# Reordered prologue of the attention trunk: modulation phases split by token half, with later adaLN pieces and the second half of the x tiles rescheduled

A Trainium2 kernel in raw Bass, reviewed for correctness before it was run.

## The reference

~~~python
import math
import jax, jax.numpy as jnp
from jax import lax
import numpy as np
D_MODEL = 1024
BATCH = 1
SEQ = 1024
DEPTH = 2
CHUNK = 64
Q_BLOCK = 128
N_MIXERS = 2
BRANCH_WIDTH = D_MODEL
IN_WIDTH = 4 * BRANCH_WIDTH
SB_HEADS = 16
SB_HEAD_DIM = BRANCH_WIDTH // SB_HEADS
DIFF_HEADS = 8
DIFF_HEAD_DIM = BRANCH_WIDTH // (2 * DIFF_HEADS)
N_DIFF_LAYERS = DEPTH // N_MIXERS
ALIBI_MAX_EXP = 8.0
RMS_EPS = 1e-6
NEG_INF = -1e30
kernel_name = "hybrid_stickbreak_diffattn_adaln_trunk"
def rms_norm(x, g):
    xf = x.astype(jnp.float32)
    y = xf * lax.rsqrt(jnp.mean(xf * xf, axis=-1, keepdims=True) + RMS_EPS)
    return (y * g.astype(jnp.float32)).astype(x.dtype)
def split_query_blocks(t):
    s, e = t.shape[-2], t.shape[-1]
    t = t.reshape(t.shape[:-2] + (s // Q_BLOCK, Q_BLOCK, e))
    return jnp.moveaxis(t, -3, 0)
def merge_query_blocks(t):
    nb, b, h, q, e = t.shape
    t = jnp.moveaxis(t, 0, 2).reshape(b, h, nb * q, e)
    return t.transpose(0, 2, 1, 3).reshape(b, nb * q, h * e)
def alibi_slopes(n_heads):
    exps = jnp.arange(1, n_heads + 1, dtype=jnp.float32) * (ALIBI_MAX_EXP / n_heads)
    return jnp.exp2(-exps)
def stick_breaking_attention(qkv):
    b, s, _ = qkv.shape
    q, k, v = jnp.split(qkv, 3, axis=-1)
    heads = lambda t: t.reshape(b, s, SB_HEADS, SB_HEAD_DIM).transpose(0, 2, 1, 3)
    q, k, v = heads(q), heads(k), heads(v)
    key_pos = jnp.arange(s)
    scale = SB_HEAD_DIM ** -0.5
    def block(args):
        qb, blk = args
        q_pos = blk * Q_BLOCK + jnp.arange(Q_BLOCK)
        strict = key_pos[None, :] < q_pos[:, None]
        logits = jnp.einsum('bhqd,bhsd->bhqs', qb, k).astype(jnp.float32) * scale
        log_beta = jax.nn.log_sigmoid(logits)
        log_keep = jnp.where(strict, log_beta - logits, 0.0)
        between = lax.cumsum(log_keep, axis=3, reverse=True) - log_keep
        weights = jnp.where(strict, jnp.exp(log_beta + between), 0.0)
        return jnp.einsum('bhqs,bhsd->bhqd', weights.astype(v.dtype), v)
    out = lax.map(block, (split_query_blocks(q), jnp.arange(s // Q_BLOCK)))
    return merge_query_blocks(out)
def diff_attention(qkv, lam, g_sub, lam_init):
    b, s, _ = qkv.shape
    q, k, v = jnp.split(qkv, 3, axis=-1)
    qk_heads = lambda t: t.reshape(b, s, DIFF_HEADS, 2, DIFF_HEAD_DIM).transpose(3, 0, 2, 1, 4)
    q, k = qk_heads(q), qk_heads(k)
    v = v.reshape(b, s, DIFF_HEADS, 2 * DIFF_HEAD_DIM).transpose(0, 2, 1, 3)
    lamf = lam.astype(jnp.float32)
    lam_full = jnp.exp(jnp.sum(lamf[0] * lamf[1])) - jnp.exp(jnp.sum(lamf[2] * lamf[3])) + lam_init
    slopes = alibi_slopes(DIFF_HEADS)
    key_pos = jnp.arange(s)
    key_chunk = key_pos // CHUNK
    scale = DIFF_HEAD_DIM ** -0.5
    def block(args):
        qb, blk = args
        q_pos = blk * Q_BLOCK + jnp.arange(Q_BLOCK)
        visible = key_chunk[None, :] <= (q_pos // CHUNK)[:, None]
        dist = jnp.abs(q_pos[:, None] - key_pos[None, :]).astype(jnp.float32)
        bias = jnp.where(visible[None], -slopes[:, None, None] * dist[None], NEG_INF)
        logits = jnp.einsum('nbhqd,nbhsd->nbhqs', qb, k).astype(jnp.float32) * scale + bias[None, None]
        probs = jax.nn.softmax(logits, axis=-1)
        weights = probs[0] - lam_full * probs[1]
        return jnp.einsum('bhqs,bhse->bhqe', weights.astype(v.dtype), v)
    out = lax.map(block, (split_query_blocks(q), jnp.arange(s // Q_BLOCK)))
    out = merge_query_blocks(out).reshape(b, s, DIFF_HEADS, 2 * DIFF_HEAD_DIM)
    out = rms_norm(out, g_sub) * (1.0 - lam_init)
    return out.reshape(b, s, BRANCH_WIDTH)
def diff_lambda_init(layer_idx):
    return 0.8 - 0.6 * math.exp(-0.3 * layer_idx)
def setup_inputs(seed: int = 0) -> dict:
    key = jax.random.key(seed)
    ks = jax.random.split(key, 12)
    d = D_MODEL
    f = jnp.float32
    x = jax.random.normal(ks[0], (BATCH, SEQ, d), f)
    c = jax.random.normal(ks[1], (BATCH, d), f)
    w_ada = jax.random.normal(ks[2], (DEPTH, d, 3 * d), f) * (0.5 * d ** -0.5)
    b_ada = jax.random.normal(ks[3], (DEPTH, 3 * d), f) * 0.01
    g_pre = 1.0 + 0.1 * jax.random.normal(ks[4], (DEPTH, d), f)
    g_post = 1.0 + 0.1 * jax.random.normal(ks[5], (DEPTH, d), f)
    w_in = jax.random.normal(ks[6], (DEPTH, d, IN_WIDTH), f) * d ** -0.5
    w_out = jax.random.normal(ks[7], (DEPTH, BRANCH_WIDTH, d), f) * BRANCH_WIDTH ** -0.5
    diff_lambda = 0.1 * jax.random.normal(ks[8], (N_DIFF_LAYERS, 4, DIFF_HEAD_DIM), f)
    diff_subln = 1.0 + 0.1 * jax.random.normal(ks[9], (N_DIFF_LAYERS, 2 * DIFF_HEAD_DIM), f)
    return {"x": x, "c": c, "w_ada": w_ada, "b_ada": b_ada, "g_pre": g_pre, "g_post": g_post,
            "w_in": w_in, "w_out": w_out, "diff_lambda": diff_lambda, "diff_subln": diff_subln}
def reference(x, c, w_ada, b_ada, g_pre, g_post, w_in, w_out, diff_lambda, diff_subln):
    cond = jax.nn.silu(c)
    for i in range(DEPTH):
        ada = cond @ w_ada[i] + b_ada[i]
        shift, scale, gate = jnp.split(ada[:, None, :], 3, axis=-1)
        h = rms_norm(x, g_pre[i]) * (1.0 + scale) + shift
        u = h @ w_in[i]
        mix_in, z = u[..., :3 * BRANCH_WIDTH], u[..., 3 * BRANCH_WIDTH:]
        if i % N_MIXERS == 0:
            y = stick_breaking_attention(mix_in)
        else:
            j = i // N_MIXERS
            y = diff_attention(mix_in, diff_lambda[j], diff_subln[j], diff_lambda_init(i))
        y = (y * jax.nn.silu(z)) @ w_out[i]
        x = x + gate * rms_norm(y, g_post[i])
    return x
_drawn_inputs = setup_inputs
def setup_inputs(seed=0):
    import zlib
    import numpy as np
    out = dict(_drawn_inputs(seed))
    spreads = {}
    factors = {'b_ada': 3.234}
    for name, (base, spread) in spreads.items():
        noise = np.random.default_rng([zlib.crc32(name.encode()), seed]).standard_normal(out[name].shape)
        drawn = base * np.exp(spread * noise) if base else spread * noise
        out[name] = __import__('jax').numpy.asarray(drawn.astype(out[name].dtype))
    for name, factor in factors.items():
        out[name] = (out[name] * factor).astype(out[name].dtype)
    return out
~~~

## The kernel before

This version passed the check below.

Parts that the change does not touch are left out, as marked.

~~~python
import math
import concourse.bass as bass
from concourse import mybir
F32 = mybir.dt.float32
F32R = mybir.dt.float32r
BF16 = mybir.dt.bfloat16
I32 = mybir.dt.int32
ALU = mybir.AluOpType
ACT = mybir.ActivationFunctionType
AX = mybir.AxisListType
P = 128
D = 1024
S = 1024
KT = D // P
NT = S // P
HALF = 512
PAIRS = D // P
HD = 64
GW = 2 * P
NG = NT // 2
SCALE = HD ** -0.5
CHUNK = 64
EPS = 1e-6
NEG = -1e30
DEPTH = 2
CREDIT = 32
AHEAD = NT // 2
MULS = 3
GROUP = MULS * KT
KB = 1024
# ... lines 31 to 51 left out
def trunk(nc, x, c, w_ada, b_ada, g_pre, g_post, w_in, w_out, diff_lambda, diff_subln, out):
# ... lines 53 to 55 left out
    x1 = nc.dram_tensor("x_between", [S, D], F32, kind="Internal").ap()
    gate_rows = nc.dram_tensor("gate_rows", [DEPTH, D], F32, kind="Internal").ap()
    m = {}
    m["h_hi"] = sb("h_hi", [P, KT, S], F32R, 0)
    m["h_lo"] = sb("h_lo", [P, KT, S], F32R, 32)
    m["wo_hi"] = sb("wo_hi", [P, KT, D], F32R, 0)
# ... lines 62 to 107 left out
    m["pm"] = [nc.alloc_psum_tensor(f"bank{i}", [P, HALF], F32) for i in range(8)]
# ... lines 109 to 114 left out
    outp.append(OutProjection(nc, m, sb, 1, outp[0]))
    sems = {name: nc.alloc_semaphore("o_" + name) for name in (
        "gate_loaded", "squares", "summed", "mean_done", "root_done", "rstd_done", "scaled", "added", "next_squares",
        "next_mean", "next_root", "next_rstd", "next_scaled", "turned", "left_kept", "right_kept")}
    for name in ("x_loaded", "stored"):
        sems[name] = [nc.alloc_semaphore(f"o_{name}{slot}") for slot in range(2)]
    stick_breaking(nc, m, pro, proj[0], outp[0], w_out[0], w_ada, gate_rows)
    project_out(nc, m, sb, sems, 0, outp[0], x, x1, gate_rows, proj[1])
    differential(nc, m, proj[1], outp[1], w_out[1])
    project_out(nc, m, sb, sems, 1, outp[1], x1, out, gate_rows, None)
class Prologue:
    PIECE = 4 * P
    OPS = KT + 1
    LOW = KT // 2
    LINKS = 3 * 2 + 3
    T = ((0, 1), (6, 7), (0, 1), (6, 7), (6, 7), (4, 1), (6, 7), (4, 1))
    ACC = ((3, 4), (0, 1), (6, 7))
    ROWS = ((0, KT), (KT, 3 * KT * DEPTH), (7 * KT, KT * DEPTH), (9 * KT, KT * DEPTH), (11 * KT, 1))
    N_ROWS = 11 * KT + 1
    def __init__(self, nc, m, sb, proj, inputs):
        self.nc, self.m, self.proj, self.inputs = nc, m, proj, inputs
        self.xt = [sb(f"p_x{t}", [P, D], F32, (16 if t < 4 else 48) + 4 * (t % 4)) for t in range(NT)]
        self.junk = sb("p_junk", [P, D], F32, 112)
        self.acc = [[sb(f"p_acc{r}{e}", [P, self.PIECE], F32, 120 - 4 * r + 2 * e) for e in range(2)] for r in range(2)]
        self.ada_w = [sb(f"p_ada{i}", [P, KT, self.PIECE], F32, 128 + 16 * i) for i in range(4)]
        self.h32 = [sb(f"p_h32_{r}", [P, HALF], F32, 200 + 2 * r) for r in range(2)]
        v_hi, v_raw = sb("p_v_hi", [P, KT, P], F32R, 192), sb("p_v_raw", [P, KT, P], F32, 196)
        v_lo = sb("p_v_lo", [P, KT, P], F32R, 196)
        self.w_hi, self.w_raw, self.w_lo = m["w_hi"] + [v_hi], m["w_raw"] + [v_raw], m["w_lo"] + [v_lo]
        self.ada_row = sb("p_ada_row", [1, self.PIECE], F32, 124)
        self.lam_in = sb("p_lam_in", [P, 4, HD], F32, 126)
# ... lines 146 to 152 left out
        def sem(name):
            return nc.alloc_semaphore("p_" + name)
        self.loaded = [sem(f"x_loaded{t}") for t in range(NT)]
        self.ada_in = [[sem(f"ada_loaded{i}{h}") for h in range(2)] for i in range(4)]
        self.v_loaded, self.vec_in, self.lam_loaded = sem("v_loaded"), sem("vec_loaded"), sem("lam_loaded")
        self.zeroed, self.consts, self.vec_turned = sem("zeroed"), sem("consts"), sem("vec_turned")
        self.cond_sig_done, self.cond_done = sem("cond_sig_done"), sem("cond_done")
        self.squares, self.mean_done, self.root_done = sem("squares"), sem("mean_done"), sem("root_done")
        self.rstd_done, self.scaled, self.turned = sem("rstd_done"), sem("scaled"), sem("turned")
        self.left_kept, self.right_kept = sem("left_kept"), sem("right_kept")
        self.acc_done, self.row_done, self.row_kept = sem("acc_done"), sem("row_done"), sem("row_kept")
        self.cols_done, self.chain = sem("cols_done"), sem("vector_chain")
        self.lam_sum, self.lam_exp = sem("lam_sum"), sem("lam_exp")
        self.hi_done, self.full_done = sem("h_hi_done"), sem("h_full_done")
        self.even_done, self.odd_done = sem("h_lo_even_done"), sem("h_lo_odd_done")
        self.links = 0
    def units(self, phase):
        low, high = range(self.LOW), range(self.LOW, KT)
        return (([(k, 0) for k in low], [(k, 1) for k in low],
                 [(k, half) for k in high for half in range(2)])[phase], (0, self.LOW, 2 * self.LOW)[phase])
    def sync(self, sp):
        x, w_ada, w_in = self.inputs["x"], self.inputs["w_ada"], self.proj.w_in
        def tile(t):
            sp.dma_start(self.xt[t][:, :], x[t * P:(t + 1) * P, :]).then_inc(self.loaded[t], 16)
        def ada(i, h):
            at = (0, D, self.PIECE, D + self.PIECE)[i]
            ks = slice(h * self.LOW, (h + 1) * self.LOW)
            sp.dma_start(self.ada_w[i][:, ks, :], w_ada[0, h * HALF:(h + 1) * HALF, at:at + self.PIECE]
                         .rearrange("(k p) f -> p k f", p=P)).then_inc(self.ada_in[i][h], 16)
        def weights(kind, signal):
            sp.dma_start(self.w_raw[kind][:, :, :],
                         w_in[:, kind * D:kind * D + P].rearrange("(k p) f -> p k f", p=P)).then_inc(signal, 16)
        for t in range(4):
            tile(t)
        for h in range(2):
            ada(0, h)
        ada(1, 0)
        weights(0, self.proj.loaded[0])
        ada(1, 1)
        weights(1, self.proj.loaded[1])
        for t in range(4, NT):
            tile(t)
        weights(2, self.v_loaded)
        for i in range(2, 4):
            for h in range(2):
                ada(i, h)
    def gpsimd(self, pool):
        nc, m = self.nc, self.m
        nc.gpsimd.memset(m["ident"][:, :], 0.0).then_inc(self.zeroed, 1)
        nc.gpsimd.memset(m["mask_b"][:, :], 0.0).then_inc(self.zeroed, 1)
        nc.gpsimd.memset(m["ones"][:, :], 1.0).then_inc(self.zeroed, 1)
        nc.gpsimd.memset(m["ident_b"][:, :], 0.0).then_inc(self.zeroed, 1)
        nc.gpsimd.memset(m["eps"][:, :], EPS).then_inc(self.zeroed, 1)
        pool.wait_ge(self.zeroed, 5)
        for t in (m["ident"], m["ident_b"]):
            nc.gpsimd.affine_select(out=t[:, :], in_=t[:, :], compare_op=ALU.not_equal, fill=1.0, base=0,
                                    pattern=[[-1, P]], channel_multiplier=1).then_inc(self.consts, 1)
        nc.gpsimd.affine_select(out=m["mask_b"][:, :], in_=m["mask_b"][:, :], compare_op=ALU.is_gt, fill=NEG,
                                base=0, pattern=[[-1, P]], channel_multiplier=1).then_inc(self.consts, 1)
        def weights_lo(kind):
            pool.wait_ge(self.proj.hi_done, done(kind))
            nc.gpsimd.tensor_tensor(self.w_lo[kind][:, :, :], self.w_raw[kind][:, :, :],
                                    self.w_hi[kind][:, :, :].bitcast(F32), ALU.subtract).then_inc(self.proj.lo_done, 1)
        def h_lo(phase):
            units, first = self.units(phase)
            for n, (k, half) in enumerate(units, first):
                if n % 2:
# ... lines 220 to 222 left out
                    nc.gpsimd.tensor_tensor(m["h_lo"][:, k, cols], self.h32[1][:, :],
                                            m["h_hi"][:, k, cols].bitcast(F32), ALU.subtract).then_inc(self.odd_done, 1)
        weights_lo(0)
        weights_lo(1)
# ... lines 227 to 230 left out
    def scalar(self, act):
# ... lines 232 to 252 left out
        def keep_left(t):
            act.wait_ge(self.turned, t + 1)
            t4 = m["pm"][self.T[t][0]][:, :].rearrange("p (k t) -> p k t", t=P)
            nc.scalar.activation(m["y"][:, 0:4, t * P:(t + 1) * P], t4, ACT.Copy).then_inc(self.left_kept, 1)
        def weights_hi(kind, signal):
            act.wait_ge(signal, 16)
            nc.scalar.activation(self.w_hi[kind][:, :, :], self.w_raw[kind][:, :, :],
                                 ACT.Copy).then_inc(self.proj.hi_done, 1)
        def h_hi(phase):
            for k, half in self.units(phase)[0]:
                cols = slice(half * HALF, (half + 1) * HALF)
                nc.scalar.activation(m["h_hi"][:, k, cols], m["y"][:, k, cols], ACT.Identity,
                                     bias=m["add_col"][0][:, k:k + 1],
                                     scale=m["mul_col"][0][:, k:k + 1]).then_inc(self.hi_done, 1)
        for t in range(4):
            statistics(t)
            if t:
                keep_left(t - 1)
        keep_left(3)
        act.wait_ge(self.row_done, 1)
        nc.scalar.activation(self.ada_row[:, :], self.row[0:1, :], ACT.Copy).then_inc(self.row_kept, 1)
        weights_hi(0, self.proj.loaded[0])
        weights_hi(1, self.proj.loaded[1])
        act.wait_ge(self.left_kept, 4)
        act.wait_ge(self.right_kept, 4)
        act.wait_ge(self.chain, 3)
        h_hi(0)
        for t in range(4, NT):
            statistics(t)
            if t > 4:
                keep_left(t - 1)
        keep_left(NT - 1)
        act.wait_ge(self.left_kept, NT)
        act.wait_ge(self.right_kept, NT)
        h_hi(1)
        weights_hi(2, self.v_loaded)
        act.wait_ge(self.chain, 6)
        h_hi(2)
    def vector(self, dve):
        nc, m, st = self.nc, self.m, self.m["stat"]
        lam_init = 0.8 - 0.6 * math.exp(-0.3 * 1)
        def link(instruction):
            self.links += 1
            instruction.then_inc(self.chain, 1)
            dve.wait_ge(self.chain, self.links)
        def normalise(t):
            dve.wait_ge(self.squares, t + 1)
            nc.vector.tensor_scalar(st[:, 4 * t + 1:4 * t + 2], st[:, 4 * t:4 * t + 1], 1.0 / D, EPS,
                                    ALU.mult, ALU.add).then_inc(self.mean_done, 1)
            dve.wait_ge(self.root_done, t + 1)
            nc.vector.reciprocal(st[:, 4 * t + 3:4 * t + 4], st[:, 4 * t + 2:4 * t + 3]).then_inc(self.rstd_done, 1)
            dve.wait_ge(self.rstd_done, t + 1)
            nc.vector.tensor_scalar(self.xt[t][:, :], self.xt[t][:, :], st[:, 4 * t + 3:4 * t + 4], None,
                                    ALU.mult).then_inc(self.scaled, 1)
        def keep_right(t):
            dve.wait_ge(self.turned, t + 1)
            t4 = m["pm"][self.T[t][1]][:, :].rearrange("p (k t) -> p k t", t=P)
            nc.vector.tensor_copy(m["y"][:, 4:8, t * P:(t + 1) * P], t4).then_inc(self.right_kept, 1)
        def accumulate(i):
            n = i - 1
            acc, first = self.acc[n % 2], self.OPS * n
            if n == 2:
                dve.wait_ge(self.cols_done, 1)
            for k in range(KT):
                a, w, cond = acc[k % 2][:, :], self.ada_w[i][:, k, :], m["cond"][:, k:k + 1]
                if k % self.LOW == 0:
                    dve.wait_ge(self.ada_in[i][k // self.LOW], 16)
                if k < 2:
                    ins = nc.vector.tensor_scalar(a, w, cond, None, ALU.mult)
# ... lines 322 to 326 left out
            nc.vector.tensor_tensor(acc[0][:, :], acc[0][:, :], acc[1][:, :], ALU.add).then_inc(self.acc_done, 1)
        def columns(batch):
            ks = slice(batch * self.LOW, (batch + 1) * self.LOW)
            of_scale = slice(KT + batch * self.LOW, KT + (batch + 1) * self.LOW)
            dve.wait_ge(self.cols_done, 2 * batch + 1)
            link(nc.vector.tensor_tensor(m["add_col"][0][:, ks], self.cols[:, ks], m["ada_cols"][:, 0, ks], ALU.add))
            link(nc.vector.tensor_tensor(self.scale1[:, ks], self.cols[:, of_scale], m["ada_cols"][:, 0, of_scale],
                                         ALU.add))
            link(nc.vector.scalar_tensor_tensor(out=m["mul_col"][0][:, ks], in0=self.scale1[:, ks], scalar=1.0,
                                                in1=m["g_cols"][:, 0, ks], op0=ALU.add, op1=ALU.mult))
        def modulate(phase):
            units, first = self.units(phase)
            for n, (k, half) in enumerate(units, first):
                cols = slice(half * HALF, (half + 1) * HALF)
                h32 = self.h32[n % 2][:, :]
                if n >= 3 and n % 2:
                    dve.wait_ge(self.odd_done, n // 2)
                nc.vector.tensor_scalar(h32, m["y"][:, k, cols], m["mul_col"][0][:, k:k + 1],
                                        m["add_col"][0][:, k:k + 1], ALU.mult, ALU.add).then_inc(self.full_done, 1)
                if n % 2 == 0:
                    dve.wait_ge(self.full_done, n + 1)
                    dve.wait_ge(self.hi_done, n + 1)
                    nc.vector.tensor_tensor(m["h_lo"][:, k, cols], h32, m["h_hi"][:, k, cols].bitcast(F32),
                                            ALU.subtract).then_inc(self.even_done, 1)
                    dve.wait_ge(self.even_done, n // 2 + 1)
# ... lines 352 to 361 left out
        for j in range(2):
            nc.vector.tensor_tensor_reduce(out=self.lam_prod[:, j, :], in0=self.lam_in[:, 2 * j, :],
                                           in1=self.lam_in[:, 2 * j + 1, :], scale=1.0, scalar=0.0,
                                           op0=ALU.mult, op1=ALU.add,
                                           accum_out=self.lam_sums[:, j:j + 1]).then_inc(self.lam_sum, 1)
        for t in range(4):
            normalise(t)
            if t:
                keep_right(t - 1)
        keep_right(3)
        accumulate(1)
        columns(0)
        dve.wait_ge(self.left_kept, 4)
        dve.wait_ge(self.right_kept, 4)
        modulate(0)
        for t in range(4, NT):
            normalise(t)
            if t > 4:
                keep_right(t - 1)
        keep_right(NT - 1)
        dve.wait_ge(self.left_kept, NT)
        dve.wait_ge(self.right_kept, NT)
        modulate(1)
        accumulate(2)
        accumulate(3)
        columns(1)
        modulate(2)
        dve.wait_ge(self.lam_exp, 1)
        link(nc.vector.tensor_tensor(m["lam"][:, 0:1], self.lam_sums[:, 3:4], self.lam_sums[:, 2:3], ALU.subtract))
        link(nc.vector.tensor_scalar(m["lam"][:, 2:3], m["lam"][:, 0:1], -lam_init, None, ALU.add))
        link(nc.vector.tensor_scalar(m["lam"][:, 3:4], m["lam"][:, 1:2], 1.0 - lam_init, None, ALU.mult))
    def tensor(self, pe):
        nc, m = self.nc, self.m
        def turn(t):
            pe.wait_ge(self.scaled, t + 1)
            if t in (2, 3, 6, 7):
                pe.wait_ge(self.left_kept, t - 1)
                pe.wait_ge(self.right_kept, t - 1)
            for k in range(KT):
                mm = nc.tensor.transpose(m["pm"][self.T[t][k // 4]][:, k % 4 * P:(k % 4 + 1) * P],
                                         self.xt[t][:, k * P:(k + 1) * P], m["ident"][:, :])
            mm.then_inc(self.turned, 1)
        def columns(i):
            at = (0, KT, self.LOW, KT + self.LOW)[i]
            if i == 0:
                pe.wait_ge(self.row_kept, 1)
            else:
                pe.wait_ge(self.acc_done, self.OPS * i)
            for j in range(self.LOW):
                cols = slice(j * P, (j + 1) * P)
                if i == 0:
                    w, one = self.ada_row[0:1, cols], m["ones"][0:1, 0:1]
                else:
                    w, one = self.acc[(i - 1) % 2][0][:, cols], m["ones"][:, 0:1]
                mm = nc.tensor.matmul(self.cols[:, at + j:at + j + 1], w, one, start=True, stop=True)
            return mm
        def project(kind, phase):
            units, first = self.units(phase)
            for n, (k, half) in enumerate(units, first):
                pe.wait_ge(self.hi_done, n + 1)
                pe.wait_ge((self.even_done, self.odd_done)[n % 2], n // 2 + 1)
                for part in range(MULS):
                    w = (self.w_hi, self.w_hi, self.w_lo)[part][kind]
                    h = (m["h_hi"], m["h_lo"], m["h_hi"])[part]
                    mm = nc.tensor.matmul(m["pm"][self.ACC[kind][half]][:, :], w[:, k, :],
                                          h[:, k, half * HALF:(half + 1) * HALF],
                                          start=(k == 0 and part == 0), stop=(k == KT - 1 and part == MULS - 1))
                if k == KT - 1:
                    mm.then_inc(self.proj.group_done, 1)
        pe.wait_ge(self.consts, 3)
        pe.wait_ge(self.vec_in, 16 * len(self.ROWS))
        nc.tensor.transpose(self.vec_t[:, 0:self.N_ROWS], self.vec[0:self.N_ROWS, :],
                            m["ident"][0:self.N_ROWS, 0:self.N_ROWS]).then_inc(self.vec_turned, 1)
        for t in range(4):
            turn(t)
        pe.wait_ge(self.cond_done, 1)
        for k in range(KT):
            if k % self.LOW == 0:
                pe.wait_ge(self.ada_in[0][k // self.LOW], 16)
            mm = nc.tensor.matmul(self.row[0:1, :], m["cond"][:, k:k + 1], self.ada_w[0][:, k, :],
                                  start=(k == 0), stop=(k == KT - 1))
        mm.then_inc(self.row_done, 1)
        columns(0)
        columns(1).then_inc(self.cols_done, 1)
        for kind in range(2):
            pe.wait_ge(self.proj.lo_done, done(kind))
            if kind == 0:
                pe.wait_ge(self.left_kept, 4)
                pe.wait_ge(self.right_kept, 4)
            project(kind, 0)
        for t in range(4, NT):
            turn(t)
        pe.wait_ge(self.left_kept, NT)
        pe.wait_ge(self.right_kept, NT)
        for kind in range(2):
            project(kind, 1)
        pe.wait_ge(self.proj.lo_done, done(2))
        project(2, 0)
        project(2, 1)
        for i in range(2, 4):
            columns(i).then_inc(self.cols_done, 1)
        for kind in range(3):
            project(kind, 2)
class Modulation:
    def __init__(self, nc, m, layer, tag):
        self.nc, self.m, self.layer = nc, m, layer
        self.hi_done = nc.alloc_semaphore(f"{tag}_h_hi_done")
        self.full_done = nc.alloc_semaphore(f"{tag}_h_full_done")
        self.even_done = nc.alloc_semaphore(f"{tag}_h_lo_even_done")
        self.odd_done = nc.alloc_semaphore(f"{tag}_h_lo_odd_done")
    def columns(self, k):
        return self.m["mul_col"][self.layer][:, k:k + 1], self.m["add_col"][self.layer][:, k:k + 1]
    def scalar(self, act):
        for k in range(KT):
            mul, add = self.columns(k)
            self.nc.scalar.activation(self.m["h_hi"][:, k, :], self.m["y"][:, k, :], ACT.Identity, bias=add,
                                      scale=mul).then_inc(self.hi_done, 1)
    def vector(self, dve):
        for k in range(KT):
            mul, add = self.columns(k)
            h32 = self.m["h32"][k % 2][:, :]
            if k >= 3 and k % 2:
                dve.wait_ge(self.odd_done, k // 2)
            self.nc.vector.tensor_scalar(h32, self.m["y"][:, k, :], mul, add, ALU.mult,
                                         ALU.add).then_inc(self.full_done, 1)
            if k % 2 == 0:
                dve.wait_ge(self.full_done, k + 1)
                dve.wait_ge(self.hi_done, k + 1)
                self.nc.vector.tensor_tensor(self.m["h_lo"][:, k, :], h32, self.m["h_hi"][:, k, :].bitcast(F32),
                                             ALU.subtract).then_inc(self.even_done, 1)
                dve.wait_ge(self.even_done, k // 2 + 1)
    def gpsimd(self, pool):
        for k in range(1, KT, 2):
            pool.wait_ge(self.full_done, k + 1)
            pool.wait_ge(self.hi_done, k + 1)
            self.nc.gpsimd.tensor_tensor(self.m["h_lo"][:, k, :], self.m["h32"][1][:, :],
                                         self.m["h_hi"][:, k, :].bitcast(F32), ALU.subtract).then_inc(self.odd_done, 1)
    def ready(self, pe, k):
        pe.wait_ge(self.hi_done, k + 1)
        pe.wait_ge((self.even_done, self.odd_done)[k % 2], k // 2 + 1)
class Projection:
    def __init__(self, nc, m, w_in, tag):
        self.nc, self.m, self.w_in = nc, m, w_in
        self.bank = m["pm"][6:8]
        self.loaded = [nc.alloc_semaphore(f"{tag}_w_loaded{s}") for s in range(2)]
        self.hi_done = nc.alloc_semaphore(f"{tag}_w_hi_done")
        self.lo_done = nc.alloc_semaphore(f"{tag}_w_lo_done")
        self.group_done = nc.alloc_semaphore(f"{tag}_group_done")
        self.u_done = nc.alloc_semaphore(f"{tag}_u_done")
        self.sz_done = nc.alloc_semaphore(f"{tag}_sz_done")
# ... lines 512 to 526 left out
    def load(self, sp, pair, kind):
        s = kind % 2
        sp.wait_ge(self.group_done, done(8 * pair + 2 * (kind - 2) + 1))
        sp.dma_start(self.m["w_raw"][s][:, :, :],
                     self.w_in[:, bass.ds(kind * D + pair * P, P)].rearrange("(k p) f -> p k f", p=P)
                     ).then_inc(self.loaded[s], 16)
    def split_hi(self, act, pair, kind):
        s = kind % 2
        act.wait_ge(self.loaded[s], 32 * pair + 16 * (kind // 2) + 16 - (0 if s else self.unloaded))
        act.wait_ge(self.group_done, done(8 * pair + 2 * (kind - 2) + 1))
        self.nc.scalar.activation(self.m["w_hi"][s][:, :, :], self.m["w_raw"][s][:, :, :],
                                  ACT.Copy).then_inc(self.hi_done, 1)
# ... lines 539 to 543 left out
    def multiply(self, pe, pair, first, last, modulation=None):
        m, nc = self.m, self.nc
        for n in range(first, last):
            group, i = divmod(n, GROUP)
            kind, half = divmod(group, 2)
            k, part = divmod(i, MULS)
            if modulation and kind == 0:
                k, j = divmod(n, 2 * MULS)
                half, part = divmod(j, MULS)
                i = k * MULS + part
            s = kind % 2
            if i == 0:
# ... lines 556 to 560 left out
                else:
                    pe.wait_ge(self.u_done, done(6 * pair + 2 * (kind - 1) + half))
            if modulation and kind == 0 and part == 0:
                modulation.ready(pe, k)
            w = (m["w_hi"], m["w_hi"], m["w_lo"])[part][s]
            h = (m["h_hi"], m["h_lo"], m["h_hi"])[part]
            mm = nc.tensor.matmul(self.bank[half][:, :], w[:, k, :], h[:, k, half * HALF:(half + 1) * HALF],
                                  start=(i == 0), stop=(i == GROUP - 1))
            if i == GROUP - 1:
                mm.then_inc(self.group_done, 1)
    def keep(self, engine, pair, kind, half, pack, bank=None):
        if kind == 0:
            engine.wait_ge(pack.lo_done, done(4 * pair - 1))
            engine.wait_ge(pack.hi_done, done(6 * pair - 1))
            engine.wait_ge(pack.key_lo_done, done(2 * pair - 1))
        engine.wait_ge(self.group_done, done(8 * pair + 2 * kind + half))
        dst = (self.m["uq"], self.m["uk"], self.m["uv"])[kind][:, half * HALF:(half + 1) * HALF]
        bank = bank or self.bank[half]
# ... lines 579 to 583 left out
class Packing:
    def __init__(self, nc, m, tag):
        self.nc, self.m = nc, m
        self.hi_done = nc.alloc_semaphore(f"{tag}_pack_hi_done")
        self.lo_done = nc.alloc_semaphore(f"{tag}_pack_lo_done")
        self.key_lo_done = nc.alloc_semaphore(f"{tag}_key_lo_done")
# ... lines 590 to 617 left out
class OutProjection:
    def __init__(self, nc, m, sb, layer, before=None):
# ... lines 620 to 630 left out
        def sem(name):
            return nc.alloc_semaphore(f"o_{name}")
# ... lines 633 to 637 left out
    def load_weights(self, sp, w_out):
        for k in range(0, KT, 2):
            sp.dma_start(self.m["wo_raw"][:, k:k + 2, :], w_out[k * P:(k + 2) * P, :]
                         .rearrange("(k p) f -> p k f", p=P)).then_inc(self.weights_in[k // 2], 16)
    def weights_hi(self, act, k):
        act.wait_ge(self.weights_in[k // 2], 16 * self.layer + 16)
        self.nc.scalar.activation(self.m["wo_hi"][:, k, :], self.m["wo_raw"][:, k, :],
# ... lines 645 to 689 left out
def stick_breaking(nc, m, pro, proj, outp, w_out, w_ada, gate_rows):
    TILES = 2 * NT
    ORDER = [(t // 2 % 2, t // 4 * 2 + t % 2) for t in range(TILES)]
    CH = [len(widths(i)) for _, i in ORDER]
    CAT = [sum(CH[:t]) for t in range(TILES)]
    NCH = sum(CH)
    NB = NCH + 2
    LAG = 2
    STEPS = TILES + LAG + 1
    GROUPS = 2 * NG
    L, T, O = m["pm"][0:3], m["pm"][3:5], m["pm"][5]
    assert NCH % 3 == 0 and NB % 2 == 0
    RA = 3
    def ring(t):
        return t % RA
    EARLY = 3
    Z = shares(2 * GROUP, [1] * EARLY + [0] * (STEPS - EARLY))
    QK = shares(4 * GROUP, [0] * EARLY + [7 + ORDER[t][1] for t in range(EARLY, TILES)] + [0] * (STEPS - TILES))
    V = shares(2 * GROUP, [0] * TILES + [1] * (STEPS - TILES))
    Z_AT, U_AT, SPLIT_AT = schedule(Z, QK, V, (2, 2, 2))
    OUT = shares(KT, [0] * 7 + [1] * 5 + [0] * (STEPS - 12))
    MULTIPLY = shares(AHEAD * 2 * GROUP, [0] * 12 + [1] * (STEPS - 12))
    AHEAD_AT = [{10: (0, 1), 14: (2,), 16: (3,), STEPS - 1: (AHEAD,)}.get(s, ()) for s in range(STEPS)]
    def sem(name):
        return nc.alloc_semaphore("s_" + name)
# ... lines 715 to 719 left out
    ada_scaled, ada_summed = sem("ada_scaled"), sem("ada_summed")
    chain, gate_turned, gate_kept = sem("chain"), sem("gate_turned"), sem("gate_kept")
    gate_rows_sb = m["o_part"]
    ADA = 4
# ... lines 724 to 729 left out
    with nc.Block() as block:
        @block.sync
        def _(sp):
            pro.sync(sp)
            proj.load(sp, 0, 3)
            sp.wait_ge(pro.chain, pro.LINKS)
            def ada(p, i):
                layer, at = (1, (3 * p + i) * P) if i < 3 else (0, 2 * D + p * P)
                sp.wait_ge(ada_summed, done(ADA * p + i - 1))
                sp.dma_start(m["ada_piece"][:, :, :], w_ada[layer, :, bass.ds(at, P)]
                             .rearrange("(k p) f -> p k f", p=P)).then_inc(ada_in, 16)
            with sp.Fori(0, PAIRS - 1) as p:
                proj.load(sp, p + 1, 0)
                ada(p, 0)
                proj.load(sp, p + 1, 1)
                ada(p, 1)
                ada(p, 2)
                proj.load(sp, p + 1, 2)
                ada(p, 3)
                proj.load(sp, p + 1, 3)
            for i in range(2):
                ada(PAIRS - 1, i)
            sp.wait_ge(proj.group_done, done(8 * PAIRS - 1))
            outp.load_weights(sp, w_out)
            for i in range(2, ADA):
                ada(PAIRS - 1, i)
            sp.wait_ge(gate_kept, 1)
            sp.dma_start(gate_rows.rearrange("l (k f) -> (l k) f", f=P),
                         gate_rows_sb[0:DEPTH * KT, 0:P]).then_inc(outp.gate_stored, 16)
        @block.tensor
        def _(pe):
            for q in (outp.product, proj.group_done, logits, turned, o_done, ada_done):
                pe.sem_inc(q, CREDIT)
            def score(p, t):
# ... lines 764 to 789 left out
            def values(p, g):
# ... lines 791 to 800 left out
                for j in range(tiles):
                    c0 = P if j == tiles - 1 else 0
                    for w in (m["wt_hi"], m["wt_lo"]):
                        mm = nc.tensor.matmul(O[:, c0:GW], m["v"][h][:, j, :], w[:, j, c0:GW],
                                              start=(j == 0 and w is m["wt_hi"]),
                                              stop=(j == tiles - 1 and w is m["wt_lo"]))
                mm.then_inc(o_done, 1)
            def turn_values(p):
# ... lines 809 to 820 left out
            def pair(p, project):
                for s in range(STEPS):
# ... lines 823 to 827 left out
                    if not project:
                        outp.multiply(pe, MULTIPLY[s][0], sum(MULTIPLY[s]) // 2, proj)
                    if s >= 4 and s % 2 == 0:
                        values(p, s // 2 - 2)
                    if LAG <= s < TILES + LAG:
# ... lines 833 to 839 left out
            pair(PAIRS - 1, False)
            pe.wait_ge(chain, 4)
            nc.tensor.transpose(T[0][0:DEPTH * KT, 0:P], m["gate_col"][:, :], m["ident"][:, :]).then_inc(gate_turned, 1)
        @block.scalar
        def _(act):
            for q in (proj.hi_done, outp.hi_done, pack.hi_done, gates, hi_done, part_done, zsig):
                act.sem_inc(q, CREDIT)
            def sigmoids(p, t):
                i = ORDER[t][1]
                for n, (k0, w) in enumerate(widths(i)):
# ... lines 850 to 856 left out
                    nc.scalar.activation(m["b"][t % 2][:, at:at + w], L[ch % 3][:, 0:w], ACT.Sigmoid,
                                         scale=-SCALE).then_inc(gates, 1)
            def weights_hi(p, t):
                i = ORDER[t][1]
                for n, (k0, w) in enumerate(widths(i)):
# ... lines 862 to 875 left out
            def z_gate(p, half):
                y = m["y"][:, :, :].rearrange("r k t -> r (k t)")
                act.wait_ge(proj.group_done, done(8 * p + 6 + half))
                nc.scalar.activation(y[:, bass.ds(p * S + half * HALF, HALF)], proj.bank[half][:, :],
                                     ACT.Sigmoid).then_inc(zsig, 1)
# ... lines 881 to 928 left out
        def _(dve):
# ... lines 930 to 979 left out
            def finish_ada():
                g, ada = m["g_cols"], m["ada_cols"][:, :, :].rearrange("p l f -> p (l f)")
                n = 0
                def link(ins):
                    nonlocal n
                    n += 1
                    ins.then_inc(chain, 1)
                    dve.wait_ge(chain, n)
                tt = nc.vector.tensor_tensor
                dve.wait_ge(ada_kept, done(ADA * PAIRS - 1))
# ... lines 990 to 1081 left out
def differential(nc, m, proj, outp, w_out):
    MAPS = 2
    BCH = [len(widths(t)) for t in range(NT)]
    BAT = [sum(BCH[:t]) for t in range(NT)]
    CAT = [MAPS * b for b in BAT]
    NCH = MAPS * sum(BCH)
    NB = sum(BCH) + 2
    LAG = 2
    STEPS = NT + LAG + 1
    L, T, O = m["pm"][0:3], m["pm"][3:5], m["pm"][5]
    RA = 3
# ... lines 1093 to 1095 left out
    EARLY = 2
    Z = shares(2 * GROUP, [1] * EARLY + [0] * (STEPS - EARLY))
    QK = shares(4 * GROUP, [0] * EARLY + [14] + [4 + t for t in range(EARLY + 1, NT)] + [0] * (STEPS - NT))
    V = shares(2 * GROUP, [0] * NT + [1] * (STEPS - NT))
    Z_AT, U_AT, SPLIT_AT = schedule(Z, QK, V, (2, 1, 1))
    OUT = shares(KT, [0] * 4 + [1] * 3 + [0] * (STEPS - 7))
    MULTIPLY = shares(AHEAD * 2 * GROUP, [0] * 7 + [1] * (STEPS - 7))
    AHEAD_AT = [{7: (0, 1), 8: (2,), 9: (3,), STEPS - 1: (AHEAD,)}.get(s, ()) for s in range(STEPS)]
    def sem(name):
        return nc.alloc_semaphore("d_" + name)
# ... lines 1106 to 1125 left out
    with nc.Block() as block:
        @block.sync
        def _(sp):
            for kind in range(2, 4):
                proj.load(sp, 0, kind)
            with sp.Fori(0, PAIRS - 1) as p:
                for kind in range(4):
                    proj.load(sp, p + 1, kind)
            sp.wait_ge(proj.group_done, done(8 * PAIRS - 1))
            outp.load_weights(sp, w_out)
        @block.tensor
# ... lines 1137 to 1213 left out
        def _(act):
# ... lines 1215 to 1230 left out
            def keep_u(p, kind, half):
                if kind == 2:
                    act.wait_ge(turned, done(NB * (p - 1) + half))
                proj.keep(act, p, kind, half, pack)
            def weights_hi(p, t):
                for n, (k0, w) in enumerate(widths(t)):
                    b = 2 + BAT[t] + n
# ... lines 1238 to 1327 left out
        def _(dve):
# ... lines 1329 to 1390 left out
            def keep_z(p, half):
                y = m["y"][:, :, :].rearrange("r k t -> r (k t)")[:, bass.ds(p * S + half * HALF, HALF)]
                dve.wait_ge(proj.group_done, done(8 * p + 6 + half))
                nc.vector.tensor_copy(y, proj.bank[half][:, :]).then_inc(proj.sz_done, 1)
            def z_gate(p):
# ... lines 1396 to 1467 left out
def project_out(nc, m, sb, sems, layer, outp, source, target, gate_rows, next_proj):
    FRESH = NT - AHEAD
# ... lines 1470 to 1477 left out
    T = [m["pm"][4:6], m["pm"][6:8]]
# ... lines 1479 to 1483 left out
    BEFORE = NT * layer
    LOADS = 16 * (NT // 2) * layer
# ... lines 1486 to 1503 left out
    with nc.Block() as block:
# ... lines 1505 to 1521 left out
        def _(act):
# ... lines 1523 to 1552 left out
            def keep_left(n):
# ... lines 1554 to 1556 left out
                t4 = T[n % 2][0][:, :].rearrange("p (k t) -> p k t", t=P)
                nc.scalar.activation(m["y"][:, 0:4, rows(n)], t4, ACT.Copy).then_inc(left_kept, 1)
            split(1)
            finish(0)
# ... lines 1561 to 1575 left out
        def _(dve):
# ... lines 1577 to 1610 left out
            def keep_right(n):
# ... lines 1612 to 1614 left out
                t4 = T[n % 2][1][:, :].rearrange("p (k t) -> p k t", t=P)
                nc.vector.tensor_copy(m["y"][:, 4:8, rows(n)], t4).then_inc(right_kept, 1)
            split(1)
            dve.wait_ge(gate_in, 16 * layer + 16)
# ... lines 1619 to 1641 left out
        def _(pe):
# ... lines 1643 to 1653 left out
            def turn(n):
# ... lines 1655 to 1657 left out
                if n >= 2:
                    pe.wait_ge(left_kept, n - 1)
                    pe.wait_ge(right_kept, n - 1)
                for k in range(KT):
                    mm = nc.tensor.transpose(T[n % 2][k // 4][:, k % 4 * P:(k % 4 + 1) * P],
# ... lines 1663 to 1670 left out
_INS = ["x", "c", "w_ada", "b_ada", "g_pre", "g_post", "w_in", "w_out", "diff_lambda", "diff_subln"]
def kernel(**inputs):
# ... lines 1673 to 1677 left out
    for name in _INS:
# ... lines 1679 to 1682 left out
        args[name] = nc.dram_tensor(f"in_{name}_dram", a.shape, mybir.dt.from_np(a.dtype), kind="ExternalInput").ap()
    args["out"] = nc.dram_tensor("out_dram", [S, D], F32, kind="ExternalOutput").ap()
# ... lines 1685 to 1688 left out
~~~

## The change

The prologue now finishes the first half of the tokens for every contraction slice before it touches the last four x tiles. Phase 0 takes the low slices of half 0, phase 1 the high slices of half 0, and phase 2 all of half 1. The third and fourth adaLN pieces are loaded and accumulated earlier, so that all modulation columns are ready for phase 1. TensorE then has projection work while tiles 4 to 7 arrive and are normalised. The transposes of tiles 4 and 6 move from bank 6 to bank 5.

~~~diff
--- before.py
+++ after.py
@@ -126,9 +126,9 @@
     PIECE = 4 * P
     OPS = KT + 1
     LOW = KT // 2
     LINKS = 3 * 2 + 3
-    T = ((0, 1), (6, 7), (0, 1), (6, 7), (6, 7), (4, 1), (6, 7), (4, 1))
+    T = ((0, 1), (6, 7), (0, 1), (6, 7), (5, 7), (4, 1), (5, 7), (4, 1))
     ACC = ((3, 4), (0, 1), (6, 7))
     ROWS = ((0, KT), (KT, 3 * KT * DEPTH), (7 * KT, KT * DEPTH), (9 * KT, KT * DEPTH), (11 * KT, 1))
     N_ROWS = 11 * KT + 1
     def __init__(self, nc, m, sb, proj, inputs):
@@ -167,10 +167,10 @@
         self.even_done, self.odd_done = sem("h_lo_even_done"), sem("h_lo_odd_done")
         self.links = 0
     def units(self, phase):
         low, high = range(self.LOW), range(self.LOW, KT)
-        return (([(k, 0) for k in low], [(k, 1) for k in low],
-                 [(k, half) for k in high for half in range(2)])[phase], (0, self.LOW, 2 * self.LOW)[phase])
+        return (([(k, 0) for k in low], [(k, 0) for k in high],
+                 [(k, 1) for k in range(KT)])[phase], (0, self.LOW, 2 * self.LOW)[phase])
     def sync(self, sp):
         x, w_ada, w_in = self.inputs["x"], self.inputs["w_ada"], self.proj.w_in
         def tile(t):
             sp.dma_start(self.xt[t][:, :], x[t * P:(t + 1) * P, :]).then_inc(self.loaded[t], 16)
@@ -189,14 +189,14 @@
         ada(1, 0)
         weights(0, self.proj.loaded[0])
         ada(1, 1)
         weights(1, self.proj.loaded[1])
+        for i in range(2, 4):
+            for h in range(2):
+                ada(i, h)
         for t in range(4, NT):
             tile(t)
         weights(2, self.v_loaded)
-        for i in range(2, 4):
-            for h in range(2):
-                ada(i, h)
     def gpsimd(self, pool):
         nc, m = self.nc, self.m
         nc.gpsimd.memset(m["ident"][:, :], 0.0).then_inc(self.zeroed, 1)
         nc.gpsimd.memset(m["mask_b"][:, :], 0.0).then_inc(self.zeroed, 1)
@@ -276,18 +276,18 @@
         act.wait_ge(self.left_kept, 4)
         act.wait_ge(self.right_kept, 4)
         act.wait_ge(self.chain, 3)
         h_hi(0)
+        act.wait_ge(self.chain, 6)
+        h_hi(1)
         for t in range(4, NT):
             statistics(t)
             if t > 4:
                 keep_left(t - 1)
+        weights_hi(2, self.v_loaded)
         keep_left(NT - 1)
         act.wait_ge(self.left_kept, NT)
         act.wait_ge(self.right_kept, NT)
-        h_hi(1)
-        weights_hi(2, self.v_loaded)
-        act.wait_ge(self.chain, 6)
         h_hi(2)
     def vector(self, dve):
         nc, m, st = self.nc, self.m, self.m["stat"]
         lam_init = 0.8 - 0.6 * math.exp(-0.3 * 1)
@@ -373,19 +373,19 @@
         columns(0)
         dve.wait_ge(self.left_kept, 4)
         dve.wait_ge(self.right_kept, 4)
         modulate(0)
+        accumulate(2)
+        accumulate(3)
+        columns(1)
+        modulate(1)
         for t in range(4, NT):
             normalise(t)
             if t > 4:
                 keep_right(t - 1)
         keep_right(NT - 1)
         dve.wait_ge(self.left_kept, NT)
         dve.wait_ge(self.right_kept, NT)
-        modulate(1)
-        accumulate(2)
-        accumulate(3)
-        columns(1)
         modulate(2)
         dve.wait_ge(self.lam_exp, 1)
         link(nc.vector.tensor_tensor(m["lam"][:, 0:1], self.lam_sums[:, 3:4], self.lam_sums[:, 2:3], ALU.subtract))
         link(nc.vector.tensor_scalar(m["lam"][:, 2:3], m["lam"][:, 0:1], -lam_init, None, ALU.add))
@@ -425,10 +425,10 @@
                     h = (m["h_hi"], m["h_lo"], m["h_hi"])[part]
                     mm = nc.tensor.matmul(m["pm"][self.ACC[kind][half]][:, :], w[:, k, :],
                                           h[:, k, half * HALF:(half + 1) * HALF],
                                           start=(k == 0 and part == 0), stop=(k == KT - 1 and part == MULS - 1))
-                if k == KT - 1:
-                    mm.then_inc(self.proj.group_done, 1)
+                if k == KT - 1 and half:
+                    mm.then_inc(self.proj.group_done, 2)
         pe.wait_ge(self.consts, 3)
         pe.wait_ge(self.vec_in, 16 * len(self.ROWS))
         nc.tensor.transpose(self.vec_t[:, 0:self.N_ROWS], self.vec[0:self.N_ROWS, :],
                             m["ident"][0:self.N_ROWS, 0:self.N_ROWS]).then_inc(self.vec_turned, 1)
@@ -448,19 +448,19 @@
             if kind == 0:
                 pe.wait_ge(self.left_kept, 4)
                 pe.wait_ge(self.right_kept, 4)
             project(kind, 0)
+        for i in range(2, 4):
+            columns(i).then_inc(self.cols_done, 1)
+        for kind in range(2):
+            project(kind, 1)
         for t in range(4, NT):
             turn(t)
-        pe.wait_ge(self.left_kept, NT)
-        pe.wait_ge(self.right_kept, NT)
-        for kind in range(2):
-            project(kind, 1)
         pe.wait_ge(self.proj.lo_done, done(2))
         project(2, 0)
         project(2, 1)
-        for i in range(2, 4):
-            columns(i).then_inc(self.cols_done, 1)
+        pe.wait_ge(self.left_kept, NT)
+        pe.wait_ge(self.right_kept, NT)
         for kind in range(3):
             project(kind, 2)
 class Modulation:
     def __init__(self, nc, m, layer, tag):
~~~

## The check

The check is the build for the chip, then a run in the instruction-level simulator with its race detector on. The run must end, and the outputs must be finite and agree with the reference within bounds. The ways it can end:

A. it passes
B. a data race: two accesses to the same memory (SBUF, PSUM or DRAM) that nothing orders, a PSUM bank conflict among them
C. a semaphore race: a wait that different increments can meet, or an increment or clear that is not ordered with a wait and can change what the wait sees
D. deadlock or hang: instructions wait on each other for ever, whether the build finds the cycle, the simulator stops, or the run times out
E. NaN or inf turns up in an output or on the way
F. wrong values: finite, but they differ from the reference by more than the check allows
G. a read of memory that was never written or still holds another tile's data, or an access out of bounds
H. the build refuses the kernel: no space, an operand or instruction that the hardware rules do not allow, or a check of the builder such as low-precision accumulation
I. the chip stops the program with an error

## The review, before the run

**Least trusted: the SBUF aliasing of `xt` with `h_hi` and `h_lo`.**

`m["h_hi"]` is [P, KT, S] float32r at 0 KB and `m["h_lo"]` is the same at 32 KB. Each slice k takes 4 KB, so `h_hi[k]` starts at 4k KB and `h_lo[k]` at 32 + 4k KB. The x tiles sit at `(16 if t < 4 else 48) + 4 * (t % 4)`. Tiles 0..3 therefore lie on `h_hi[4..7]` (16–32 KB) and tiles 4..7 on `h_lo[4..7]` (48–64 KB).

The old phases 0 and 1 wrote only k < 4. The high slices waited for phase 2, after `left_kept` and `right_kept` had reached NT, so the aliasing was safe.

The new phase 1 is `[(k, 0) for k in high]`, and it runs before `normalise(4)`, `statistics(4)` and `turn(4)`.
- Its `h_hi` writes are safe. They land on tiles 0..3, which are already turned, and ACT has waited for both kept counters to reach 4.
- Its `h_lo` writes are not safe. For n=4, k=4, DVE writes 48–50 KB, the first 512 columns of `xt[4]`. For n=5, k=5, GpSimd writes 52–54 KB, inside `xt[5]`. Slices 6 and 7 do the same to tiles 6 and 7.

What orders these against the tile traffic?
- **DMA against `h_lo`.** SP issues `tile(4)`..`tile(7)` right after the ada pieces with no wait. Only ACT's statistics need to wait for `loaded[t]`. `modulate(1)` waits for `hi_done`, `odd_done` and the chain, none of which follows from the tile DMA. DMA write and DVE write are unordered.
- **ACT against DVE.** `statistics(4)` reads `xt[4]` after ACT's `h_hi(1)`, which does not wait for `modulate(1)`.
- **DVE against PE.** `normalise(4)` rewrites `xt[4]` in place while `project(kind, 1)` may still read `h_lo[4]`. DVE does not wait for that matmul.

The contents are wrong too, since one of tile and residual is lost. The unordered accesses come first for a check with a race detector. No line in the change moves `xt`.

**Closed suspicions**
- Accumulator banks: phases 0 and 1 of kinds 0 and 1 use banks 3 and 0. V phases 0 and 1 use bank 6. Turns 4..7 use 5, 7, 4 and 1, so they are disjoint. Phase 2 uses 4, 1 and 7 only after both kept counters reach NT.
- Bank 5: its allocation is not shown. If it holds the row, PE has already waited for `row_kept`. If it holds the columns, DVE's `columns(1)` precedes `normalise(4)`, and `turn(4)` waits for `scaled` >= 5.
- Turn reuse: turns 6 and 7 wait for the kept counts of tiles 4 and 5. Tile 4's bank 7 was emptied with tile 3.
- Unit counts: 4 + 4 + 8 = 16, with bases 0, 4 and 8. The `n // 2 + 1` waits and the h32 alternation still match.
- `group_done`: one increment of 2 per kind still totals 6. No half is announced early.
- Accumulators: `accumulate(3)` reuses `acc[0]` after `cols_done` >= 1. PE's columns 2 and 3 wait for 18 and 27 `acc_done`, and DVE's `columns(1)` waits for 3 `cols_done`. The chain reaches 6 before ACT's `h_hi(1)`.
- Progress: PE's columns 2 and 3 precede `project(kind, 1)`, which precedes the turns. DVE and ACT follow the same order. `weights_hi(2)` needs only `v_loaded`. The hidden GpSimd calls must keep `h_lo(1)` before `weights_lo(2)`, as the old ACT order suggests.
- Numerics: each accumulator bank opens with `start` at k == 0, part 0, and no other group opens there until it closes.

Chances: A 3%, B 87%, C 1%, D 3%, E 1%, F 3%, G 1%, H 1%, I 0%.

Forecast: B

## The result

The version failed with a data race.

~~~text
RaceCondition: Single-core race (core 0)
WRITE(h_lo_50) without proper synchronization with prior op READ(p_x4_114) which is Activation instruction #32, but this WRITE is only synchronized with Activation instructions through #28.
Prior Instruction I-2038 : ACT Activation wait:S[p_x_loaded4]>=16 out=[dt.float32@p_junk_118_set:[[1024, 128], [1, 1024]], dt.float32@stat_109_set+16:[[32, 128], [1, 1]]] in=[dt.float32@p_x4_114_set:[[1024, 128], [1, 1024]], 0, 1, 0] func=ActivationFunctionType.Square  update:S[p_squares]++1
Current Instruction I-2915 : DVE TensorTensor wait:S[p_h_hi_done]>=5 out=[dt.float32r@h_lo_50_set+4096:[[8192, 128], [1, 512]]] in=[dt.float32@p_h32_0_127_set:[[512, 128], [1, 512]], dt.float32@h_hi_49_set+4096:[[8192, 128], [1, 512]]] op=AluOpType.subtract  update:S[p_h_lo_even_done]++1
~~~

## The repair

A later version passed the same check. Against the failing version:

~~~diff
--- before.py
+++ after.py
@@ -127,19 +127,19 @@
     OPS = KT + 1
     LOW = KT // 2
     LINKS = 3 * 2 + 3
     T = ((0, 1), (6, 7), (0, 1), (6, 7), (5, 7), (4, 1), (5, 7), (4, 1))
     ACC = ((3, 4), (0, 1), (6, 7))
     ROWS = ((0, KT), (KT, 3 * KT * DEPTH), (7 * KT, KT * DEPTH), (9 * KT, KT * DEPTH), (11 * KT, 1))
     N_ROWS = 11 * KT + 1
     def __init__(self, nc, m, sb, proj, inputs):
         self.nc, self.m, self.proj, self.inputs = nc, m, proj, inputs
-        self.xt = [sb(f"p_x{t}", [P, D], F32, (16 if t < 4 else 48) + 4 * (t % 4)) for t in range(NT)]
+        self.xt = [sb(f"p_x{t}", [P, D], F32, (16 if t < 4 else 128) + 4 * (t % 4)) for t in range(NT)]
         self.junk = sb("p_junk", [P, D], F32, 112)
         self.acc = [[sb(f"p_acc{r}{e}", [P, self.PIECE], F32, 120 - 4 * r + 2 * e) for e in range(2)] for r in range(2)]
         self.ada_w = [sb(f"p_ada{i}", [P, KT, self.PIECE], F32, 128 + 16 * i) for i in range(4)]
         self.h32 = [sb(f"p_h32_{r}", [P, HALF], F32, 200 + 2 * r) for r in range(2)]
         v_hi, v_raw = sb("p_v_hi", [P, KT, P], F32R, 192), sb("p_v_raw", [P, KT, P], F32, 196)
         v_lo = sb("p_v_lo", [P, KT, P], F32R, 196)
         self.w_hi, self.w_raw, self.w_lo = m["w_hi"] + [v_hi], m["w_raw"] + [v_raw], m["w_lo"] + [v_lo]
         self.ada_row = sb("p_ada_row", [1, self.PIECE], F32, 124)
         self.lam_in = sb("p_lam_in", [P, 4, HD], F32, 126)
@@ -187,18 +187,19 @@
         for h in range(2):
             ada(0, h)
         ada(1, 0)
         weights(0, self.proj.loaded[0])
         ada(1, 1)
         weights(1, self.proj.loaded[1])
         for i in range(2, 4):
             for h in range(2):
                 ada(i, h)
+        sp.wait_ge(self.row_done, 1)
         for t in range(4, NT):
             tile(t)
         weights(2, self.v_loaded)
     def gpsimd(self, pool):
         nc, m = self.nc, self.m
         nc.gpsimd.memset(m["ident"][:, :], 0.0).then_inc(self.zeroed, 1)
         nc.gpsimd.memset(m["mask_b"][:, :], 0.0).then_inc(self.zeroed, 1)
         nc.gpsimd.memset(m["ones"][:, :], 1.0).then_inc(self.zeroed, 1)
         nc.gpsimd.memset(m["ident_b"][:, :], 0.0).then_inc(self.zeroed, 1)
~~~

## Which parts matter

Each of these was run through the same check:

- only the part of the repair at lines 136 to 136 (from `self.xt = [sb(f"p_x{t}", [P, D], F32, (16 if t < 4 else 48) + 4 * (t %`) of the failing version: failed with a data race ("RaceCondition: Single-core race (core 0) / WRITE(p_x4_114) without proper synchronization with prior op WRITE(p_ada0_123) that updates p_ada_loaded00 to 16, but this WRITE only waited on p_ada_loaded00 >= 0. Both are SDMA packets (numbered per (queue, engine) ring, over the whole run, in the order their producers registered them): prior is packets on HWDGE queue of SP (qSPDynamicHW) engines 0,1,2,3,4,5,6,7,8,9,10,11,12,13,14,15 (#4 on engine 0); current is packets on HWDGE queue of SP (qSPDynamicHW) engines 0,1,2,3,4,5,6,7,8,9,10,11,12,13,14,15 (#14 on e")
- only the part of the repair at lines 196 to 196 (from `for t in range(4, NT):`) of the failing version: failed with a data race, as before

## Why

**The cause.** `self.xt` places tiles 4..7 at `(16 if t < 4 else 48) + 4 * (t % 4)`, which is 48–64 KB. `m["h_lo"]` starts at 32 KB, and each contraction slice takes 1024 × 4 bytes = 4 KB. `h_lo[4]`..`h_lo[7]` are therefore the same bytes as `xt[4]`..`xt[7]`.

In the passing version, phases 0 and 1 touched only k < 4. The high slices came in phase 2, after `left_kept` and `right_kept` had reached NT, so the tiles were already dead. The change makes phase 1 `[(k, 0) for k in high]`. On DVE it places `modulate(1)` ahead of the `normalise(t)` loop for t = 4..7. The lifetimes of tile and residual now overlap, and the address line was left as it was.

**How the message arises.** The refused write is `h_lo_50_set+4096`. 4096 / 1024 = 4, and the run is 512 long, so this is k = 4, half 0. That is unit n = 4, the first of phase 1. It waits for `p_h_hi_done` >= 5, which is n + 1, and reads `h32[0]`, as an even n does.

ACT issues four `h_hi` activations for phase 1, n = 4..7, and then the Square of `statistics(4)`. If n = 4 is #28, n = 5, 6 and 7 are #29 to #31 and the Square is #32. Those are the two numbers the tool prints. DVE has seen ACT only through #28, and no wait reaches the Square that reads `p_x4`.

The tool lists the Square as the prior operation. After `modulate(1)`, in DVE's order, `normalise(4)` would then scale a tile whose first 512 columns had become residuals.

**What the repair does.** Two lines matter, and the runs of parts show that neither is enough alone.

- The address becomes `128` for t >= 4, so tiles 4..7 sit at 128–144 KB and leave `h_lo` altogether. This removes the reported conflict. Alone it still races, because those 16 KB are exactly `ada_w[0]` (8 × 512 × 4 bytes). The tool then reports WRITE(p_x4_114) against WRITE(p_ada0_123).
- `sp.wait_ge(self.row_done, 1)` before the tile loads orders that new sharing. PE waits for both halves of `ada_in[0]`, reads `ada_w[0]` in the row matmuls, and signals `row_done` on the last one. Past the wait, the pieces have landed and been read. In the printed code `accumulate` uses only `ada_w[1..3]`. The wait alone fails as before, since the tiles still lie on `h_lo`.

The wait does not block for good: the SP loads that PE needs for `row_done`, tiles 0..3 and `ada(0, h)`, are issued before it, and the version with it ran to its end.

Together they are a cure and not a silencing. A mere wait of DVE on `squares` before `h_lo[4]` is written would order the reported pair, yet `normalise(4)` would still read residuals (not run). Holding the tile loads until PE has finished `project(kind, 1)` for kinds 0 and 1 would not do either: `project(2, 1)` reads the same slices of `h_lo` after the turns (not run).

The bank change in `T`, the increment of 2 on `group_done`, and the earlier ada pieces stay as they were in the version that passes. None of them is the fault.

**Not settled.** The tool stops at one pair. The tile DMA against the DVE write, GpSimd's writes at k = 5 and 7, and `normalise(4)` against PE's reads of `h_lo[4]` follow from the code but were not reported. No run shows how far the outputs would have been off.

## On a chip

It would do harm on a chip, whatever the timing. `project(1, 1)` waits until half 0 of `h_lo[4..7]` is written, then `turn(4)`..`turn(7)` read the tiles from the same bytes, and then `project(2, 1)` reads half 0 of `h_lo[4..7]` again for V. The bytes cannot serve both, so the tile or the residual is lost, and the result is wrong with no error from this cause. Timing decides only how much of the tile and the residual is lost, and where. This rests on the addresses and waits in the code, and on the Trainium skill's page "Trainium Architecture — The Big Picture", which says that engines run independently and that unsynchronised access to the same memory is a real hazard.

## The review in hindsight

The forecast was right and so was its cause. The step that decided it was turning the `sb` offsets into byte ranges: tiles 4..7 "on `h_lo[4..7]` (48–64 KB)", set against the new phase 1. The line "`statistics(4)` reads `xt[4]` after ACT's `h_hi(1)`, which does not wait for `modulate(1)`" is the very pair the tool printed, and "For n=4, k=4, DVE writes 48–50 KB" is the very write.

One sentence is right but is left without its proof: "The contents are wrong too, since one of tile and residual is lost." The proof is in PE's order: the residuals are written before `project(1, 1)` ends, the turns read the tiles after it, and `project(2, 1)` needs the residuals again after the turns. The choice of B did not need it.

## What to carry to other kernels

When a change moves work earlier, recompute the byte range of every buffer it writes and list what else lives there; an address shared by lifetime is only as safe as the old order of phases. When a repair moves a buffer onto another, the new neighbour needs its own ordering: here the move alone failed with a second race until the loads waited for the last reader. Ask also whether a missing wait is the real fault, since ordering two owners of the same bytes does not help if the first still needs its data.
